# A change to a kernel

A Trainium2 kernel in raw Bass. Each change is traced through the code before it is run; then its result is given, and at the end why.

## The inputs

From the reference program:

~~~python
D_MODEL = 1024
BATCH = 1
SEQ = 512
DEPTH = 2
DEC_BATCH = 1
DEC_SEQ = 512
PAST_LEN = 128
MLA_HEADS = 8
MLA_NOPE = 64
MLA_ROPE = 32
MLA_V = 64
Q_LORA = 256
KV_LORA = 128
ROPE_THETA = 10000.0
Q_BLOCK = 128
GDN_HEADS = 8
GDN_DK = 64
GDN_DV = 64
CONV_WIDTH = 3
CHUNK = 64
D_FF = -(-8 * D_MODEL // (3 * 256)) * 256
NORM_EPS = 1e-6
MIX_WIDTH = MLA_HEADS * MLA_V + GDN_HEADS * GDN_DV
QKV_CH = GDN_HEADS * (2 * GDN_DK + GDN_DV)
IN_SPLITS = (Q_LORA, KV_LORA, MLA_ROPE, QKV_CH, GDN_HEADS * GDN_DV, 2 * GDN_HEADS, 2 * GDN_HEADS)
IN_COLS = sum(IN_SPLITS)
IN_SPLIT_POINTS = tuple(int(v) for v in np.cumsum(IN_SPLITS)[:-1])
kernel_name = "hymba_mla_gdn_bidir_encoder"
_drawn_inputs = setup_inputs
def setup_inputs(seed: int = 0) -> dict:
    key = jax.random.key(seed)
    ks = jax.random.split(key, 20)
    f32 = jnp.float32
    def w(k, shape, fan_in):
        return jax.random.normal(k, shape, f32) * (fan_in ** -0.5)
    def gain(k, shape):
        return 1.0 + 0.02 * jax.random.normal(k, shape, f32)
    dt = jnp.exp(jax.random.uniform(ks[12], (DEPTH, 2, GDN_HEADS), f32, math.log(1e-3), math.log(1e-1)))
    return {
        "x_prompt": jax.random.normal(ks[0], (BATCH, SEQ, D_MODEL), f32),
        "x_sample": jax.random.normal(ks[1], (DEC_BATCH, DEC_SEQ, D_MODEL), f32),
        "norm_attn": gain(ks[2], (DEPTH, D_MODEL)),
        "w_in": w(ks[3], (DEPTH, D_MODEL, IN_COLS), D_MODEL),
        "q_norm": gain(ks[4], (DEPTH, Q_LORA)),
        "w_q_up": w(ks[5], (DEPTH, Q_LORA, MLA_HEADS * (MLA_NOPE + MLA_ROPE)), Q_LORA),
        "kv_norm": gain(ks[6], (DEPTH, KV_LORA)),
        "w_kv_up": w(ks[7], (DEPTH, KV_LORA, MLA_HEADS * (MLA_NOPE + MLA_V)), KV_LORA),
        "conv_w": w(ks[8], (DEPTH, CONV_WIDTH, QKV_CH), CONV_WIDTH),
        "a_log": jnp.log(jax.random.uniform(ks[9], (DEPTH, 2, GDN_HEADS), f32, 1.0, 16.0)),
        "dt_bias": dt + jnp.log(-jnp.expm1(-dt)),
        "gdn_norm": gain(ks[10], (DEPTH, GDN_DV)),
        "w_out": w(ks[11], (DEPTH, MIX_WIDTH, D_MODEL), MIX_WIDTH),
        "norm_ffn": gain(ks[13], (DEPTH, D_MODEL)),
        "w_gate": w(ks[14], (DEPTH, D_MODEL, D_FF), D_MODEL),
        "w_up": w(ks[15], (DEPTH, D_MODEL, D_FF), D_MODEL),
        "w_down": w(ks[16], (DEPTH, D_FF, D_MODEL), D_FF),
        "norm_final": gain(ks[17], (D_MODEL,)),
    }
def setup_inputs(seed=0):
    import zlib
    import numpy as np
    out = dict(_drawn_inputs(seed))
    spreads = {}
    factors = {'q_norm': 8.0, 'kv_norm': 8.0, 'gdn_norm': 3.859, 'norm_ffn': 2.701, 'norm_final': 2.867}
    for name, (base, spread) in spreads.items():
        noise = np.random.default_rng([zlib.crc32(name.encode()), seed]).standard_normal(out[name].shape)
        drawn = base * np.exp(spread * noise) if base else spread * noise
        out[name] = __import__('jax').numpy.asarray(drawn.astype(out[name].dtype))
    for name, factor in factors.items():
        out[name] = (out[name] * factor).astype(out[name].dtype)
    return out
~~~

## The kernel

This version passes the check below. Parts that the changes do not touch are left out, as marked.

~~~python
from contextlib import ExitStack
import numpy as np
import concourse.bass as bass
from concourse import mybir
F32 = mybir.dt.float32
F32R = mybir.dt.float32r
ALU = mybir.AluOpType
ACT = mybir.ActivationFunctionType
AX_X = mybir.AxisListType.X
P = 128
D = 1024
KD = D // P
S = 512
NSEQ = 2
DEPTH = 2
HEADS = 8
NOPE, ROPE, DV = 64, 32, 64
QK = NOPE + ROPE
Q_LORA, KV_LORA = 256, 128
FF = 2816
NF = FF // P
EPS = 1e-6
ATT_SCALE = float(QK) ** -0.5
CH = 64
NCH = S // CH
PAIRS = HEADS // 2
# ... lines 27 to 30 left out
W_IN, W_Q, W_KV, W_OUT, W_GU, W_DOWN = 20, 2, 2, KD, 2 * NF, 3 * KD
B_Q = W_IN
B_KV = B_Q + W_Q
B_OUT = B_KV + W_KV
B_GU = B_OUT + W_OUT
B_DOWN = B_GU + W_GU
BLOCKS = B_DOWN + W_DOWN
BW = KD * P
T_Q = W_IN
T_KN = T_Q + HEADS
T_V = T_KN + HEADS
T_OUT = T_V + S // P
T_GU = T_OUT + KD
T_DOWN = T_GU + 2 * NF
TILES = T_DOWN + KD
# ... lines 46 to 54 stand in the diff
def constants():
    t = np.arange(CH)
    cols, at = [], {}
    def add(name, m):
        full = np.zeros((P, m.shape[1]), np.float32)
# ... lines 60 to 89 left out
    pos = np.arange(S, dtype=np.float32)
# ... lines 91 to 99 left out
def build(nc, xT, w_in, w_q, w_kv, w_out, w_gu, w_down, par, gfin, const, out):
    _, at = constants()
    with ExitStack() as ctx:
        base = 17536
        total = (229344 - base) // 4
        pos = 0
        def take(name, shape, dt=F32):
            nonlocal pos
            n = int(np.prod(shape[1:]))
            assert pos + n <= total, (name, pos + n, total)
            t = nc.alloc_sbuf_tensor_at(name, shape, dt, offset=base + 4 * pos)
            pos += (n + 7) // 8 * 8
            return t
# ... lines 113 to 120 left out
        PAR = take("PAR", [P, NPAR])
        GFIN = take("GFIN", [P, KD])
        NEGA = take("NEGA", [P, 1])
        stat = take("stat", [P, 4, 4])
        sq = take("sq", [P, 2, S])
        rstd = take("rstd", [P, S])
        tmp = take("tmp", [P, 2, S])
        region = pos
        PRJ = take("PRJ", [P, W_IN, S])
        O = PRJ[:, 0:4, :]
# ... lines 131 to 136 stand in the diff
        VS = take("VS", [P, 2, S // P, DV])
        here, pos = pos, h_at + PAIRS * S
        RT = take("RT", [P, 2, S])
        pos = here
        pos = work
        PEXP = take("PEXP", [P, 2, S])
        PT = take("PT", [P, S // P, S])
        pos = work
# ... lines 145 to 150 stand in the diff
            g["r"] = take(f"r{d}", [P, BD])
            g["dtm"], g["db"] = g["r"][:, 0:SW], g["r"][:, SW:]
            g["ssc"] = take(f"ssc{d}", [P, BD])
            g["wk"], g["mt"] = g["ssc"][:, 0:SW], g["ssc"][:, SW:]
            g["rr"] = take(f"rr{d}", [P, 2 * SW])
            g["dte"] = take(f"dte{d}", [P, 2 * SW])
            g["kq"] = take(f"kq{d}", [P, PAIRS, 2, CH])
# ... lines 158 to 161 left out
            here, pos = pos, h_at + (d * KD + PAIRS) * S
            for n in ("kc", "vc", "kbe", "st"):
                g[n] = take(f"{n}{d}", [P, BD])
            pos = here
# ... lines 166 to 168 left out
        pos = region
# ... lines 170 to 172 left out
        def c(name, rows=slice(0, P)):
            a, n = at[name]
            return C[rows, a:a + n]
# ... lines 176 to 189 left out
        bank = [ctx.enter_context(nc.psum_tensor(f"bank{i}", [P, S], F32)) for i in range(8)]
        ss_bank = bank[7]
        def sem(name):
            return ctx.enter_context(nc.semaphore(name))
        const_loaded, x_loaded, par_loaded = sem("const_loaded"), sem("x_loaded"), sem("par_loaded")
        out_written = [sem("out_written0"), sem("out_written1")]
        w_loaded = [sem("w_loaded0"), sem("w_loaded1")]
        w_hi, w_lo, down_part = sem("w_hi_ready"), sem("w_lo_ready"), sem("down_part_used")
        sq_ready, sq_used, ln_ready, rstd_ready = (
            sem("sq_ready"), sem("sq_used"), sem("ln_ready"), sem("rstd_ready"))
        tmp_ready, hi_ready, lo_ready = sem("tmp_ready"), sem("hi_ready"), sem("lo_ready")
        tile_ready = sem("tile_ready")
        tile_free = [sem("tile_free0"), sem("tile_free1")]
        conv_step, silu_ready = sem("conv_step"), sem("silu_ready")
        krope_parts, krope_ready = sem("krope_parts"), sem("krope_ready")
        qrope_parts, qrope_ready = sem("qrope_parts"), sem("qrope_ready")
        head_staged = sem("head_staged")
        sc_ready, max_ready, bias_ready, exp_ready, rsum_ready, prob_ready = (
            sem("scores_ready"), sem("max_ready"), sem("bias_ready"), sem("exp_ready"), sem("rsum_ready"),
            sem("prob_ready"))
        pt_psum, pt_ready, yhi_ready, ylo_ready = (
            sem("pt_psum_ready"), sem("pt_ready"), sem("yhi_ready"),
            sem("ylo_ready"))
# ... lines 213 to 218 stand in the diff
                   "mt_at nat_psum kv masked b1_psum y_psum y_ready z_psum zt_psum t_ready tt_ready ks_psum r_ready vn_psum "
                   "vn_ready su_psum o_psum scaled state_new o_added").split()
        gs = [{n: sem(f"{n}{d}") for n in per_dir} for d in range(2)]
        B = [bank[0:3] + bank[6:7], bank[3:6] + bank[7:8]]
        def wait_x(e, it, half):
            for b in range(2):
                e.wait_ge(tile_free[b], it * (TILES // 2) + (half * (T_GU // 2) + 1))
        def wait_tile_out(e, it, t):
            e.wait_ge(tile_free[t % 2], it * (TILES // 2) + (t // 2 + 2))
        def alone(e):
            e.sem_inc(idle[str(e.engine)], 1)
        block = ctx.enter_context(nc.Block())
        @block.sync
        def _(e):
# ... lines 233 to 239 left out
            with e.Fori(0, DEPTH) as L, e.Fori(0, NSEQ) as s:
                it = L * NSEQ + s
                wait_x(e, it, 0)
                e.dma_start(PAR[:, :], par[bass.ds(L, 1), :, :].rearrange("o p n -> p (o n)")).then_inc(par_loaded, 16)
                def load(b, slot, src, width):
                    e.wait_ge(w_lo, it * BLOCKS + (b + 1))
                    e.dma_start(Wraw[:, slot, 0:width], src).then_inc(w_loaded[slot], 16)
# ... lines 247 to 266 left out
            for s in range(NSEQ):
                for k in range(KD):
                    e.wait_ge(fin_ready, s * KD + k + 1)
                    e.dma_start(out[s, k], tmp[:, k % 2, :]).then_inc(out_written[k % 2], 16)
            for slot in range(2):
                e.wait_ge(out_written[slot], 16 * NSEQ * KD // 2)
        @block.scalar
        def _(e):
            e.wait_ge(const_loaded, 32)
            e.wait_ge(x_loaded, 16 * NSEQ)
            def square(inp, q0, k):
                e.wait_ge(sq_used, q0 + (k + 1 + (k == 0)))
                alone(e)
                e.activation(sq[:, k % 2, :], inp, ACT.Square).then_inc(sq_ready, 1)
            def root(n0, n, q0, k, width):
                e.wait_ge(sq_used, q0 + (k + 2))
                e.activation(rstd[:, :], ss_bank[:, :], ACT.Ln, scale=1.0 / width, bias=c("eps"))\
                    .then_inc(ln_ready, 1)
                e.wait_ge(ln_ready, n0 + (n + 2))
                e.activation(rstd[:, :], rstd[:, :], ACT.Exp, scale=-0.5).then_inc(rstd_ready, 1)
            with e.Fori(0, DEPTH) as L, e.Fori(0, NSEQ) as s:
                it = e.snap(L * NSEQ + s)
                n0, q0, l0, m0 = it * SUMS, it * SQUARES, it * SPLITS, it * TMPS
                b0, t0 = it * BLOCKS, it * TILES
                def split_w(b, slot, width, used):
                    e.wait_ge(w_loaded[slot], b0 * 8 + ((b - slot) * 8 + 16))
                    if used is not None:
                        e.wait_ge(used[0], used[1])
                    e.activation(Whi[:, slot, 0:width], Wraw[:, slot, 0:width], ACT.Copy).then_inc(w_hi, 1)
                def after_tile(t):
                    return tile_ready, t0 + (t + 1)
                def split_tmp(l, dst):
                    e.wait_ge(tmp_ready, m0 + (l + 1))
                    e.activation(dst, tmp[:, l % 2, :], ACT.Copy).then_inc(hi_ready, 1)
                wait_x(e, it, 0)
                for b in range(2):
                    split_w(b, b, BW, None)
                for k in range(KD):
                    square(x_tile(s, k), q0, k)
                root(n0, 0, q0, KD, D)
                for k in range(KD):
                    split_tmp(k, H_hi[:, k, :])
                for t in range(W_IN):
                    b = t + 2
                    split_w(b, b % 2, BW, after_tile(t))
                    if PT_Q <= t < PT_Z:
                        wait_tile_out(e, it, t)
# ... lines 314 to 330 stand in the diff
                split_w(B_KV, 0, S, after_tile(T_Q + 3))
                split_w(B_KV + 1, 1, S, after_tile(T_Q + 7))
                split_w(B_OUT, 0, BW, after_tile(T_KN + 7))
                for t in range(T_V, T_V + S // P):
                    e.wait_ge(tile_ready, t0 + (t + 1))
                    e.activation(V[:, t - T_V, :], bank[t % 2][:, :], ACT.Copy).then_inc(tile_free[t % 2], 1)
                split_w(B_OUT + 1, 1, BW, after_tile(T_V + 3))
                with e.Fori(0, PAIRS) as hp:
                    for odd in range(2):
# ... lines 340 to 345 left out
                        for j in range(4):
# ... lines 347 to 349 left out
                            e.activation(PEXP[:, j % 2, :], bank[2 + j % 2][:, :], ACT.Exp, bias=stat[:, j, 1:2],
                                         scale=ATT_SCALE, accum_out=stat[:, j, 2:3]).then_inc(exp_ready, 1)
# ... lines 352 to 354 left out
                    e.wait_ge(pv_done[1], it * PAIRS + hp + 2)
                    alone(e)
                    e.activation(tile_of(H_hi, hp), bank[6][:, :], ACT.Copy).then_inc(yhi_ready, 1)
                e.wait_ge(par_loaded, it * 16 + 16)
                e.wait_ge(g_zero, it + 1)
                e.activation(G2[0:16, 0, :], PRJ[0:16, PT_MISC, :], ACT.Abs, bias=PAR[0:16, C_DT:C_DT + 1])\
# ... lines 361 to 377 stand in the diff
                e.wait_ge(gt_ready, it + 1)
                e.wait_ge(l2_ready, it * 8 + 8)
                def chunk_of(d, n):
                    return (NCH - 1) - n if d else n
                def stage_cols(d, n):
                    for to, fr in ((4, 8), (12, 0)):
                        e.activation(gdn[d]["col"][:, to:to + 4],
                                     GT[:, bass.ds(chunk_of(d, n), 1), fr + d * 4:fr + d * 4 + 4]
                                     .rearrange("p o g -> p (o g)"), ACT.Copy).then_inc(gs[d]["staged"], 1)
                def stage_kq(d, n):
                    for i, t in enumerate((PT_K, PT_Q)):
                        e.activation(gdn[d]["kq"][:, :, i, :], PRJ[:, t:t + PAIRS, bass.ds(chunk_of(d, n) * CH, CH)],
                                     ACT.Copy)
                def stage_diagonal(d, n, nm, t):
# ... lines 392 to 395 left out
                    cp.then_inc(gs[d]["kv_staged"], 1)
                def decays(st):
                    for d in range(2):
                        g, q = gdn[d], gs[d]
                        e.wait_ge(q["decay_psum"], st + 1)
                        e.activation(g["dte"][:, :], B[d][3][:, :], ACT.Exp).then_inc(q["decay_exp"], 1)
                        e.wait_ge(q["beta_psum"], st + 1)
                        e.activation(g["col"][:, 0:4], B[d][1][:, SW:SW + 4], ACT.Exp)
                        e.activation(g["col"][:, 8:12], B[d][1][:, SW + 4:SW + 8], ACT.Exp).then_inc(q["cols_exp"], 1)
# ... lines 405 to 433 left out
                for d in range(2):
                    g, q = gdn[d], gs[d]
                    e.wait_ge(q["o_added"], it * NCH + 1)
                    e.wait_ge(q["state_new"], it * (NCH + 1) + 1)
                    alone(e)
                    stage_cols(d, 0)
                for d in range(2):
                    stage_kq(d, 0)
                    stage_diagonal(d, 0, "kc", PT_K)
                    stage_diagonal(d, 0, "vc", PT_V)
                decays(it * NCH)
# ... lines 445 to 457 stand in the diff
                    for j in range(2):
                        split_w(i + (B_OUT + 2 + j), j, BW, after_tile(i + (T_OUT + j)))
                wait_x(e, it, 1)
                for k in range(KD):
                    square(x_tile(s, k), q0, Q_FFN + k)
                root(n0, N_FFN, q0, Q_FFN + KD, D)
                for k in range(KD):
                    split_tmp(L_FFN + k, H_hi[:, k, :])
                def gate_up(f, last):
                    for j in range(2):
                        fj = f + j
                        for m in range(2):
# ... lines 470 to 473 left out
                            if m == 0:
                                e.activation(SG[:, j, :], bank[0][:, :], ACT.Silu).then_inc(tile_free[0], 1)
                        e.wait_ge(tile_free[1], it * (TILES // 2) + (fj + (T_GU // 2 + 2)))
                        alone(e)
                        e.activation(tile_of(A_hi, fj) if not last else A_hi[:, fj, :],
                                     tmp[:, (L_A + j) % 2, :], ACT.Copy).then_inc(hi_ready, 1)
# ... lines 480 to 504 left out
            for s in range(NSEQ):
                q0 = DEPTH * NSEQ * SQUARES + s * KD
# ... lines 507 to 512 left out
        def _(e):
            e.wait_ge(const_loaded, 32)
            with e.Fori(0, DEPTH) as L, e.Fori(0, NSEQ) as s:
                it = e.snap(L * NSEQ + s)
                l0, b0, t0 = it * SPLITS, it * BLOCKS, it * TILES
                def low_w(b, slot, width):
                    e.wait_ge(w_hi, b0 + (b + 1))
                    e.tensor_tensor(Wlo[:, slot, 0:width], Wraw[:, slot, 0:width],
                                    Whi[:, slot, 0:width].bitcast(F32), ALU.subtract).then_inc(w_lo, 1)
                def low_tmp(l, parity, dst, hi):
                    e.wait_ge(hi_ready, l0 + (l + 1))
                    e.tensor_tensor(dst, tmp[:, parity, :], hi.bitcast(F32), ALU.subtract).then_inc(lo_ready, 1)
                for b in range(2):
# ... lines 526 to 537 stand in the diff
                    low_w(B_OUT + b, b, BW)
                wait_tile_out(e, it, T_V + 2)
                wait_tile_out(e, it, T_V + 3)
                e.wait_ge(qrope_ready, it * HEADS + HEADS)
                alone(e)
                with e.Fori(0, PAIRS) as hp:
                    for odd in range(2):
                        e.wait_ge(pv_done[odd], it * PAIRS + hp + 1)
                        alone(e)
                        e.tensor_copy(RT[0:QK, odd, :], tile_of(QH, hp * 2 + odd, slice(0, QK))).then_inc(head_staged, 1)
                        e.tensor_copy(VS[:, odd, :, :], V[:, :, bass.ds((hp * 2 + odd) * DV, DV)])\
                            .then_inc(head_staged, 1)
                e.wait_ge(ylo_ready, it * PAIRS + PAIRS + 1)
                alone(e)
                e.memset(G[0:48, :], 0.0).then_inc(g_zero, 1)
                e.wait_ge(gate_step, it * 5 + 5)
                e.wait_ge(decay_step, it * 3 + 3)
                alone(e)
                e.memset(O, 0.0).then_inc(o_zero, 1)
                for d in range(2):
                    for n in ("kc", "vc", "st"):
                        ms = e.memset(gdn[d][n][:, :], 0.0)
                    ms.then_inc(gs[d]["state_new"], 1)
                def decay_rhs(st):
                    for d in range(2):
                        g, q = gdn[d], gs[d]
                        e.wait_ge(q["staged"], st * 2 + 2)
                        e.tensor_tensor(pairs(g["rr"][:, 0:SW]), spread(g["col"][:, 12:16], PAIRS),
                                        each(c(f"upto{d}")), ALU.mult).then_inc(q["decay_rhs"], 1)
                        e.tensor_tensor(pairs(g["rr"][:, SW:]), spread(g["col"][:, 4:8], PAIRS),
                                        each(c("eye_pair")), ALU.mult).then_inc(q["decay_rhs"], 1)
                def step(n, last):
                    st = e.snap(it * NCH + n)
                    for l in range(LEVELS):
                        for d in range(2):
# ... lines 573 to 580 left out
                            e.tensor_tensor(halves(g["ml"][:, l % 2, :]), twice(g["mt"]),
                                            join.to_broadcast([P, PAIRS, 2, CH]), ALU.mult).then_inc(q["masked"], 1)
                    for d in range(2):
# ... lines 584 to 588 left out
                        e.tensor_tensor(pairs(g["ssc"][:, :]), pairs(g["st"][:, :]),
                                        spread(g["col"][:, 8:12], PAIRS, P), ALU.mult).then_inc(q["scaled"], 1)
# ... lines 591 to 620 left out
                with e.Fori(1, KD // 2) as half:
                    j = half * 2
                    for jj in range(2):
                        for r in range(3):
                            low_w(j * 3 + (B_DOWN + 3 * jj + r), (3 * jj + r) % 2, DOWN_K[r] * P)
        @block.vector
        def _(e):
            e.wait_ge(const_loaded, 32)
            e.wait_ge(x_loaded, 16 * NSEQ)
            with e.Fori(0, DEPTH) as L, e.Fori(0, NSEQ) as s:
                it = e.snap(L * NSEQ + s)
# ... lines 632 to 641 stand in the diff
                for k in range(KD):
                    normalise(x_tile(s, k), PAR[:, C_NA + k:C_NA + k + 1], 0, k)
                for t in range(PT_Z):
                    e.wait_ge(tile_ready, t0 + (t + 1))
                    pb, free = bank[t % 2], tile_free[t % 2]
                    if t < PT_Q:
                        e.tensor_copy(PRJ[:, t, :], pb[:, :]).then_inc(free, 1)
                        continue
                    w = [PAR[:, C_CONV + 3 * (t - PT_Q) + i:C_CONV + 3 * (t - PT_Q) + i + 1] for i in range(3)]
                    y = PRJ[:, t, :]
                    e.tensor_scalar(y, pb[:, :], w[1], None, ALU.mult).then_inc(conv_step, 1)
                    e.wait_ge(conv_step, it * 24 + (2 * (t - PT_Q) + 1))
                    e.scalar_tensor_tensor(y[:, 1:S], pb[:, 0:S - 1], w[0], y[:, 1:S], ALU.mult, ALU.add)\
                        .then_inc(conv_step, 1)
# ... lines 656 to 664 stand in the diff
                    .then_inc(krope_parts, 1)
                e.wait_ge(krope_parts, it * 3 + 2)
                e.tensor_tensor(r0, r0, r1, ALU.add).then_inc(krope_parts, 1)
                e.wait_ge(krope_ready, it + 1)
                for h in range(HEADS):
                    t = T_Q + h
                    pb = bank[t % 2]
                    e.wait_ge(tile_ready, t0 + (t + 1))
                    if h:
                        e.wait_ge(qrope_ready, it * HEADS + h)
                    e.tensor_tensor(r0, pb[64:96, :], c("rope", slice(64, 96)), ALU.mult).then_inc(qrope_parts, 1)
                    e.tensor_tensor(r1, pb[96:128, :], c("rope", slice(96, 128)), ALU.mult).then_inc(qrope_parts, 1)
                    e.tensor_copy(QH[0:64, h, :], pb[0:64, :]).then_inc(tile_free[t % 2], 1)
                    e.wait_ge(qrope_parts, it * 16 + (2 * h + 2))
                    e.tensor_tensor(QH[64:96, h, :], r0, r1, ALU.add).then_inc(qrope_ready, 1)
                for h in range(HEADS):
                    t = T_KN + h
                    e.wait_ge(tile_ready, t0 + (t + 1))
                    e.tensor_copy(KH[0:64, h, :], bank[t % 2][0:64, :]).then_inc(tile_free[t % 2], 1)
                with e.Fori(0, PAIRS) as hp:
                    for odd in range(2):
                        h4 = (it * HEADS + hp * 2 + odd) * 4
                        def maximum(j):
# ... lines 688 to 691 left out
                            e.tensor_scalar(stat[:, j, 1:2], stat[:, j, 0:1], -ATT_SCALE, None, ALU.mult)\
                                .then_inc(bias_ready, 1)
                        maximum(0)
                        for j in range(4):
                            if j < 3:
                                maximum(j + 1)
                            e.wait_ge(exp_ready, h4 + (j + 1))
                            e.reciprocal(stat[:, j, 3:4], stat[:, j, 2:3]).then_inc(rsum_ready, 1)
                            e.wait_ge(rsum_ready, h4 + (j + 1))
                            e.tensor_scalar(PEXP[:, j % 2, :], PEXP[:, j % 2, :], stat[:, j, 3:4], None, ALU.mult)\
                                .then_inc(prob_ready, 1)
# ... lines 703 to 712 stand in the diff
                e.tensor_scalar(G[0:16, :], G2[0:16, 1, :], NEGA[0:16, 0:1], -1.0, ALU.mult, ALU.mult)\
# ... lines 714 to 721 stand in the diff
                        g, q = gdn[d], gs[d]
                        e.wait_ge(q["decay_exp"], st + 1)
                        e.tensor_tensor(pairs(g["dtm"]), pairs(g["dte"][:, 0:SW]), each(c(f"upto{d}")), ALU.mult)\
                            .then_inc(q["dtm"], 1)
                    for d in range(2):
                        g, q = gdn[d], gs[d]
                        e.wait_ge(q["cols_exp"], st + 1)
                        e.wait_ge(q["dtm"], st + 1)
                        e.tensor_tensor(g["db"], g["dtm"], B[d][1][:, 0:SW], ALU.mult).then_inc(q["db"], 1)
                def step(n, last):
                    st = e.snap(it * NCH + n)
                    chunk = [n, (NCH - 1) - n]
                    for d in range(2):
                        g, q = gdn[d], gs[d]
                        e.wait_ge(q["state_new"], st + it + 1)
                        e.tensor_tensor(g["wk"], g["dte"][:, SW:], B[d][1][:, 0:SW], ALU.mult).then_inc(q["db"], 1)
# ... lines 738 to 788 left out
                    for d in range(2):
# ... lines 790 to 794 left out
                        e.wait_ge(gs[1 - d]["o_added"], st + (1 + d))
                        alone(e)
                        oc = O[:, :, bass.ds(chunk[d] * CH, CH)]
                        e.tensor_tensor(oc, oc, pairs(B[d][0][:, 0:SW]), ALU.add).then_inc(q["o_added"], 1)
                decays(it * NCH)
                e.wait_ge(o_zero, it + 1)
                alone(e)
# ... lines 802 to 810 stand in the diff
                    if t == 0:
                        wait_tile_out(e, it, W_IN - 2)
                        wait_tile_out(e, it, W_IN - 1)
                    e.tensor_tensor(tmp[:, (L_Y + t) % 2, :], O[:, t, :], PRJ[:, PT_Z + t, :], ALU.mult)\
                        .then_inc(tmp_ready, 1)
                def residual(t, b, k):
                    e.wait_ge(tile_ready, t0 + t + 1)
                    xt = X[:, bass.ds(s, 1), bass.ds(k, 1), :].rearrange("p o k t -> p (o k t)")
                    e.tensor_tensor(xt, xt, bank[b][:, :], ALU.add).then_inc(tile_free[b], 1)
                with e.Fori(0, KD // 2) as half:
# ... lines 821 to 826 left out
                with e.Fori(0, NF // 2) as half:
                    f = half * 2
                    for j in range(2):
                        e.wait_ge(tile_ready, t0 + ((f + j) * 2 + (T_GU + 2)))
                        e.wait_ge(tile_free[0], it * (TILES // 2) + (f + j + (T_GU // 2 + 2)))
                        tmp_free(f + (L_A + j))
                        e.tensor_tensor(tmp[:, (L_A + j) % 2, :], SG[:, j, :], bank[1][:, :], ALU.mult)\
                            .then_inc(tile_free[1], 1)
# ... lines 835 to 839 left out
            for s in range(NSEQ):
                for k in range(KD):
                    n = s * KD + k
                    e.wait_ge(rstd_ready, DEPTH * NSEQ * SUMS + s + 1)
                    if n == 0:
                        e.wait_ge(lo_ready, DEPTH * NSEQ * SPLITS + 2)
                    if n >= 2:
                        e.wait_ge(out_written[k % 2], 16 * (n // 2))
                    e.scalar_tensor_tensor(tmp[:, k % 2, :], X[:, s, k, :], GFIN[:, k:k + 1], rstd[:, :],
                                           ALU.mult, ALU.mult).then_inc(fin_ready, 1)
        @block.tensor
        def _(e):
            e.wait_ge(const_loaded, 32)
            def sum_squares(ones, n_idx, q_idx, k, slot, first, last):
                e.wait_ge(sq_ready, q_idx + (k + 1))
                if first:
                    e.wait_ge(ln_ready, n_idx + 1)
                e.matmul(ss_bank[:, :], ones, sq[:, slot, :], start=first, stop=last).then_inc(sq_used, 1)
            with e.Fori(0, DEPTH) as L, e.Fori(0, NSEQ) as s:
                it = e.snap(L * NSEQ + s)
                n0, q0, l0 = it * SUMS, it * SQUARES, it * SPLITS
                b0, t0 = it * BLOCKS, it * TILES
                def bank_free(t, b):
                    e.wait_ge(tile_free[b], it * (TILES // 2) + ((t - b) // 2 + 1))
                def weights(b):
                    e.wait_ge(w_lo, b0 + (b + 3))
                def three(out_, w, a, first, last):
                    e.matmul(out_, w[0], a[0], start=first, stop=False)
                    e.matmul(out_, w[0], a[1], start=False, stop=False)
# ... lines 869 to 891 stand in the diff
                    if h % PAIRS == 0:
                        weights(B_Q + slot)
                    bank_free(t, t % 2)
                    for k in range(2):
                        mm = three(bank[t % 2][:, :], w_part(slot, k * S + (h % PAIRS) * P, P),
                                   (QN_hi[:, k, :], QN_lo[:, k, :]), k == 0, k == 1)
                    mm.then_inc(tile_ready, 1)
                weights(B_KV)
                for h in range(HEADS):
                    t = T_KN + h
                    bank_free(t, t % 2)
                    three(bank[t % 2][0:64, :], w_part(0, h * NOPE, NOPE), (QN_hi[:, 2, :], QN_lo[:, 2, :]),
                          True, True).then_inc(tile_ready, 1)
                weights(B_KV + 1)
                for k in range(S // P):
# ... lines 907 to 910 left out
                    three(bank[t % 2][:, :], lat, wv, True, True).then_inc(tile_ready, 1)
# ... lines 912 to 915 left out
                with e.Fori(0, PAIRS) as hp:
                    for odd in range(2):
# ... lines 918 to 926 left out
                        def turn(j):
# ... lines 928 to 930 left out
                            for k in range(4):
                                mm = e.transpose(bank[4 + j % 2][:, k * P:(k + 1) * P],
                                                 PEXP[:, j % 2, k * P:(k + 1) * P], c("eye"))
                            mm.then_inc(pt_psum, 1)
# ... lines 935 to 940 left out
                        e.wait_ge(pt_ready, h4 + 4)
                        if not odd:
                            e.wait_ge(ylo_ready, it * PAIRS + hp + 1)
                        for k in range(4):
# ... lines 945 to 950 stand in the diff
                for n in range(NCH):
                    for p in range(2):
# ... lines 953 to 960 stand in the diff
                        rr = rhs[:, p * w:(p + 1) * w] if rhs.shape[1] > w else rhs
                        mm = e.matmul(dst[:, p * w:(p + 1) * w], lhs[:, p * P:(p + 1) * P], rr,
                                      start=start, stop=stop)
                    return mm
                def decays(st):
                    for d in range(2):
                        g, q = gdn[d], gs[d]
                        e.wait_ge(q["decay_rhs"], st * 2 + 2)
                        alone(e)
# ... lines 970 to 978 left out
                def step(n, last):
# ... lines 980 to 987 left out
                    for d in range(2):
                        g, q = gdn[d], gs[d]
                        e.wait_ge(q["o_added"], st + 1)
# ... lines 991 to 1030 left out
                    if not last:
                        for d in range(2):
                            e.wait_ge(gs[d]["mt_at"], st * 2 + 2)
                        decays(st + 1)
                    for d in range(2):
# ... lines 1036 to 1041 left out
                        for p in range(PAIRS):
                            w = slice(p * P, (p + 1) * P)
                            t = slice(p * CH, (p + 1) * CH)
                            e.matmul(B[d][0][:, t], g["st"][:, w], g["qg"][:, t], start=True, stop=False)
                            mm = e.matmul(B[d][0][:, t], g["vn"][:, w], g["at"][:, t], start=False, stop=True)
                        mm.then_inc(q["o_psum"], 1)
                decays(it * NCH)
                for d in range(2):
                    betas(d)
# ... lines 1051 to 1075 stand in the diff
                    for j in range(2):
                        e.wait_ge(tile_free[j], it * (TILES // 2) + (i + (T_DOWN // 2 + 1)))
                        k0 = 0
                        for r, nk in enumerate(DOWN_K):
                            weights(i * 6 + (B_DOWN + 3 * j + r))
                            for k in range(nk):
                                mm = three(bank[j][:, :], w_part((3 * j + r) % 2, k * P, P),
                                           (A_hi[:, k0 + k, :], A_lo[:, k0 + k, :]), k0 + k == 0, k0 + k == NF - 1)
                            mm.then_inc(tile_ready if r == 2 else down_part, 1)
                            k0 += nk
            for s in range(NSEQ):
                n0, q0 = DEPTH * NSEQ * SUMS + s, DEPTH * NSEQ * SQUARES + s * KD
# ... lines 1088 to 1134 left out
~~~

## The check

Each version is built for the chip and then run in the instruction-level simulator with its race detector on. The run must end, and the outputs must be finite and agree with the reference within bounds. A version can fail by a data race, a semaphore race, a deadlock, NaN or inf, wrong values, a read of memory that it has not written, or a refusal by the build. The simulator fills memory that was never written with NaN and refuses most reads of bytes that still belong to an earlier tile.

## Change 1, to the kernel above

~~~diff
--- before.py
+++ after.py
@@ -46,9 +46,10 @@
 L_LAT, L_Y, L_FFN, L_A = KD, KD + 3, KD + 7, 2 * KD + 7
 SPLITS = L_A + NF
 TMPS = L_A
-N_LAT, N_L2, N_Y, N_FFN, SUMS = 1, 3, 11, 15, 16
-Q_LAT, Q_L2, Q_Y, Q_FFN, SQUARES = KD, KD + 3, KD + 11, KD + 15, 2 * KD + 15
+N_FFN, SUMS = 1, 2
+Q_FFN, SQUARES = KD, 2 * KD
 PT_QLAT, PT_KVLAT, PT_MISC, PT_Q, PT_K, PT_V, PT_Z = 0, 2, 3, 4, 8, 12, 16
+LAT_SQ_AT, LAT_SUM_AT = 6, 10
 ROW_B = 32
 C_NA, C_NF, C_QN, C_KVN, C_CONV, C_DT, C_ALOG, C_GN = 0, 8, 16, 18, 19, 55, 56, 57
 NPAR = 58
@@ -131,6 +132,9 @@
         work = pos
         QN_hi = take("QN_hi", [P, 3, S], F32R)
         QN_lo = take("QN_lo", [P, 3, S], F32R)
+        here = pos
+        LAT = take("LAT", [P, 5, S])
+        pos = here
         KH = take("KH", [QK, HEADS, S])
         QH = take("QH", [QK, HEADS, S])
         V = take("V", [P, S // P, HEADS * DV])
@@ -145,6 +149,10 @@
         GT = take("GT", [P, NCH, 16])
         G = take("G", [P, S])
         G2 = take("G2", [P, 2, S])
+        here = pos
+        SQ8 = take("SQ8", [P, 8, S])
+        RS8 = take("RS8", [P, 8, S])
+        pos = here
         gdn = []
         for d in range(2):
             g = {n: take(f"{n}{d}", [P, SW]) for n in "qg at".split()}
@@ -213,6 +221,9 @@
         pv_done = [sem("pv_done_even"), sem("pv_done_odd")]
         g_zero, gate_step, decay_step = sem("g_zero"), sem("gate_step"), sem("decay_step")
         gt_psum, gt_ready, l2_ready, o_zero = sem("gt_psum_ready"), sem("gt_ready"), sem("l2_ready"), sem("o_zero")
+        lat_sq, lat_sum, lat_ln, lat_rstd = sem("lat_sq_ready"), sem("lat_sum_ready"), sem("lat_ln"), sem("lat_rstd_ready")
+        head_sq, head_sum, head_ln, head_rstd = (
+            sem("head_sq_ready"), sem("head_sum_ready"), sem("head_ln"), sem("head_rstd_ready"))
         gated_step, fin_ready = sem("gated_step"), sem("fin_ready")
         idle = {str(x.engine): sem(f"idle_{i}") for i, x in enumerate((nc.tensor, nc.vector, nc.scalar, nc.gpsimd))}
         per_dir = ("staged kv_staged decay_rhs decay_psum beta_psum decay_exp cols_exp dtm db kbe_qg kk_psum "
@@ -314,17 +325,23 @@
                         e.activation(PRJ[:, t, :], PRJ[:, t, :], ACT.Silu).then_inc(silu_ready, 1)
                     elif t >= PT_Z:
                         e.activation(PRJ[:, t, :], bank[t % 2][:, :], ACT.Silu).then_inc(tile_free[t % 2], 1)
-                for t in range(PT_Q):
-                    wait_tile_out(e, it, t)
-                for k in range(2):
-                    square(PRJ[:, PT_QLAT + k, :], q0, Q_LAT + k)
-                e.wait_ge(tmp_ready, m0 + KD)
-                root(n0, N_LAT, q0, Q_LAT + 2, Q_LORA)
-                for k in range(2):
-                    split_tmp(L_LAT + k, QN_hi[:, k, :])
-                square(PRJ[:, PT_KVLAT, :], q0, Q_LAT + 2)
-                root(n0, N_LAT + 1, q0, Q_LAT + 3, KV_LORA)
-                split_tmp(L_LAT + 2, QN_hi[:, 2, :])
+                    if t == LAT_SQ_AT:
+                        for k in range(3):
+                            wait_tile_out(e, it, PT_QLAT + k)
+                        for k in range(3):
+                            e.activation(LAT[:, k, :], PRJ[:, PT_QLAT + k, :], ACT.Square).then_inc(lat_sq, 1)
+                    elif t == LAT_SUM_AT + 1:
+                        for i, width in enumerate((Q_LORA, KV_LORA)):
+                            e.wait_ge(lat_sum, it * 2 + (i + 1))
+                            e.activation(LAT[:, 3 + i, :], bank[6 + i][:, :], ACT.Ln, scale=1.0 / width, bias=c("eps"))\
+                                .then_inc(lat_ln, 1)
+                        e.wait_ge(lat_ln, it * 2 + 2)
+                        e.activation(LAT[:, 3:5, :], LAT[:, 3:5, :], ACT.Exp, scale=-0.5).then_inc(lat_rstd, 1)
+                    elif t == W_IN - 3:
+                        for k in range(2):
+                            split_tmp(L_LAT + k, QN_hi[:, k, :])
+                    elif t == W_IN - 2:
+                        split_tmp(L_LAT + 2, QN_hi[:, 2, :])
                 e.wait_ge(krope_parts, it * 3 + 3)
                 e.activation(KH[64:96, :, :], RT[64:96, 0:1, :].to_broadcast([ROPE, HEADS, S]), ACT.Copy)\
                     .then_inc(krope_ready, 1)
@@ -361,17 +378,21 @@
                     .then_inc(gate_step, 1)
                 e.wait_ge(gate_step, it * 5 + 1)
                 e.activation(G2[0:16, 0, :], G2[0:16, 0, :], ACT.Exp, scale=-1.0).then_inc(gate_step, 1)
-                e.wait_ge(gate_step, it * 5 + 2)
+                e.activation(NEGA[0:16, :], PAR[0:16, C_ALOG:C_ALOG + 1], ACT.Exp).then_inc(gate_step, 1)
+                e.activation(G[32:48, :], PRJ[32:48, PT_MISC, :], ACT.Sigmoid).then_inc(gate_step, 1)
+                e.wait_ge(gate_step, it * 5 + 4)
                 e.activation(G2[0:16, 0, :], G2[0:16, 0, :], ACT.Ln, bias=c("ones")[0:16, 0:1])\
                     .then_inc(gate_step, 1)
-                e.activation(NEGA[0:16, :], PAR[0:16, C_ALOG:C_ALOG + 1], ACT.Exp).then_inc(gate_step, 1)
-                e.activation(G[32:48, :], PRJ[32:48, PT_MISC, :], ACT.Sigmoid).then_inc(gate_step, 1)
-                e.wait_ge(silu_ready, it * 12 + 12)
-                for t in range(8):
-                    square(PRJ[:, PT_Q + t, :], q0, Q_L2 + t)
-                    if t:
-                        e.wait_ge(l2_ready, it * 8 + t)
-                    root(n0, N_L2 + t, q0, Q_L2 + t + 1, 1)
+                def head_norms(done, n, b0, width):
+                    for t in range(n):
+                        e.wait_ge(head_sum, it * 12 + (done + t + 1))
+                        e.activation(RS8[:, t, :], bank[b0 + t][:, :], ACT.Ln, scale=1.0 / width, bias=c("eps"))\
+                            .then_inc(head_ln, 1)
+                    for t in range(0, n, 2):
+                        e.wait_ge(head_ln, it * 12 + (done + t + 2))
+                        e.activation(RS8[:, t:t + 2, :], RS8[:, t:t + 2, :], ACT.Exp, scale=-0.5)\
+                            .then_inc(head_rstd, 1)
+                head_norms(0, 8, 0, 1)
                 e.wait_ge(gt_psum, it + 1)
                 e.activation(GT[:, :, :].rearrange("p n g -> p (n g)"), bank[2][:, 0:NCH * 16], ACT.Copy)\
                     .then_inc(gt_ready, 1)
@@ -445,13 +466,8 @@
                 with e.Fori(0, NCH - 1) as n:
                     step(n, False)
                 step(NCH - 1, True)
-                for d in range(2):
-                    e.wait_ge(gs[d]["o_added"], it * NCH + NCH + 1)
+                head_norms(8, 4, 2, DV)
                 for t in range(4):
-                    square(O[:, t, :], q0, Q_Y + t)
-                    if t:
-                        e.wait_ge(gated_step, it * 4 + t)
-                    root(n0, N_Y + t, q0, Q_Y + t + 1, DV)
                     split_tmp(L_Y + t, H_hi[:, 4 + t, :])
                 with e.Fori(0, W_OUT // 2) as half:
                     i = half * 2
@@ -526,12 +542,14 @@
                     low_w(b, b, BW)
                 for k in range(KD):
                     low_tmp(k, k % 2, H_lo[:, k, :], H_hi[:, k, :])
-                with e.Fori(0, W_IN // 2) as half:
+                with e.Fori(0, W_IN // 2 - 1) as half:
                     i = half * 2
                     for j in range(2):
                         low_w(i + (2 + j), j, BW)
                 for k in range(3):
                     low_tmp(L_LAT + k, (L_LAT + k) % 2, QN_lo[:, k, :], QN_hi[:, k, :])
+                for j in range(2):
+                    low_w(W_IN + j, j, BW)
                 for b in range(2):
                     low_w(B_KV + b, b, S)
                 for b in range(2):
@@ -632,10 +650,12 @@
                 n0, l0, t0 = it * SUMS, it * SPLITS, it * TILES
                 def tmp_free(l):
                     e.wait_ge(lo_ready, l0 + (l + 1 + (isinstance(l, int) and l == 0)))
-                def normalise(inp, gain, n, l):
-                    e.wait_ge(rstd_ready, n0 + (n + 1))
+                def normalise(inp, gain, n, l, scale=None):
+                    if scale is None:
+                        scale = rstd[:, :]
+                        e.wait_ge(rstd_ready, n0 + (n + 1))
                     tmp_free(l)
-                    e.scalar_tensor_tensor(tmp[:, l % 2, :], inp, gain, rstd[:, :], ALU.mult, ALU.mult)\
+                    e.scalar_tensor_tensor(tmp[:, l % 2, :], inp, gain, scale, ALU.mult, ALU.mult)\
                         .then_inc(tmp_ready, 1)
                 wait_x(e, it, 0)
                 e.wait_ge(par_loaded, it * 16 + 16)
@@ -656,9 +676,12 @@
                     e.wait_ge(conv_step, it * 24 + (2 * (t - PT_Q) + 2))
                     e.scalar_tensor_tensor(y[:, 0:S - 1], pb[:, 1:S], w[2], y[:, 0:S - 1], ALU.mult, ALU.add)\
                         .then_inc(free, 1)
+                e.wait_ge(lat_rstd, it + 1)
                 for k in range(2):
-                    normalise(PRJ[:, PT_QLAT + k, :], PAR[:, C_QN + k:C_QN + k + 1], N_LAT, L_LAT + k)
-                normalise(PRJ[:, PT_KVLAT, :], PAR[:, C_KVN:C_KVN + 1], N_LAT + 1, L_LAT + 2)
+                    normalise(PRJ[:, PT_QLAT + k, :], PAR[:, C_QN + k:C_QN + k + 1], None, L_LAT + k, LAT[:, 3, :])
+                normalise(PRJ[:, PT_KVLAT, :], PAR[:, C_KVN:C_KVN + 1], None, L_LAT + 2, LAT[:, 4, :])
+                e.wait_ge(tile_ready, t0 + W_IN)
+                alone(e)
                 r0, r1 = RT[64:96, 0, :], RT[64:96, 1, :]
                 e.tensor_tensor(r0, PRJ[64:96, PT_MISC, :], c("rope", slice(64, 96)), ALU.mult).then_inc(krope_parts, 1)
                 e.tensor_tensor(r1, PRJ[96:128, PT_MISC, :], c("rope", slice(96, 128)), ALU.mult)\
@@ -703,10 +726,16 @@
                     e.wait_ge(yhi_ready, it * PAIRS + hp + 1)
                     e.tensor_tensor(tile_of(H_lo, hp), bank[6][:, :], tile_of(H_hi, hp).bitcast(F32), ALU.subtract)\
                         .then_inc(ylo_ready, 1)
+                e.wait_ge(silu_ready, it * 12 + 12)
+                e.wait_ge(ylo_ready, it * PAIRS + PAIRS + 1)
+                alone(e)
+                for t in range(8):
+                    y = PRJ[:, PT_Q + t, :]
+                    e.tensor_tensor(SQ8[:, t, :], y, y, ALU.mult).then_inc(head_sq, 1)
                 e.wait_ge(g_zero, it + 1)
                 e.tensor_scalar(G2[0:16, 1, :], PRJ[0:16, PT_MISC, :], PAR[0:16, C_DT:C_DT + 1], 0.0, ALU.add, ALU.max)\
                     .then_inc(decay_step, 1)
-                e.wait_ge(gate_step, it * 5 + 4)
+                e.wait_ge(gate_step, it * 5 + 5)
                 e.wait_ge(decay_step, it * 3 + 1)
                 e.tensor_tensor(G2[0:16, 1, :], G2[0:16, 1, :], G2[0:16, 0, :], ALU.add).then_inc(decay_step, 1)
                 e.wait_ge(decay_step, it * 3 + 2)
@@ -714,8 +743,8 @@
                     .then_inc(decay_step, 1)
                 for t in range(8):
                     y = PRJ[:, PT_Q + t, :]
-                    e.wait_ge(rstd_ready, n0 + (N_L2 + t + 1))
-                    e.scalar_tensor_tensor(y, y, CH ** -0.5 if t < PAIRS else 1.0, rstd[:, :], ALU.mult, ALU.mult)\
+                    e.wait_ge(head_rstd, it * 6 + (t // 2 + 1))
+                    e.scalar_tensor_tensor(y, y, CH ** -0.5 if t < PAIRS else 1.0, RS8[:, t, :], ALU.mult, ALU.mult)\
                         .then_inc(l2_ready, 1)
                 def decays(st):
                     for d in range(2):
@@ -802,9 +831,14 @@
                 with e.Fori(0, NCH - 1) as n:
                     step(n, False)
                 step(NCH - 1, True)
+                for d in range(2):
+                    e.wait_ge(gs[d]["o_added"], it * NCH + NCH + 1)
+                alone(e)
                 for t in range(4):
-                    e.wait_ge(rstd_ready, n0 + (N_Y + t + 1))
-                    e.scalar_tensor_tensor(O[:, t, :], O[:, t, :], PAR[:, C_GN:C_GN + 1], rstd[:, :],
+                    e.tensor_tensor(SQ8[:, t, :], O[:, t, :], O[:, t, :], ALU.mult).then_inc(head_sq, 1)
+                for t in range(4):
+                    e.wait_ge(head_rstd, it * 6 + (4 + t // 2 + 1))
+                    e.scalar_tensor_tensor(O[:, t, :], O[:, t, :], PAR[:, C_GN:C_GN + 1], RS8[:, t, :],
                                            ALU.mult, ALU.mult).then_inc(gated_step, 1)
                     e.wait_ge(gated_step, it * 4 + (t + 1))
                     tmp_free(L_Y + t)
@@ -869,23 +903,31 @@
                     return e.matmul(out_, w[1], a[0], start=False, stop=last)
                 def w_part(slot, a, n):
                     return Whi[:, slot, a:a + n], Wlo[:, slot, a:a + n]
-                def dense(slot, b):
+                def dense(slot, b, k0=KD, split=None):
                     for k in range(KD):
+                        if k >= k0:
+                            e.wait_ge(lo_ready, l0 + (split + k + 3))
                         mm = three(bank[b][:, :], w_part(slot, k * P, P), (H_hi[:, k, :], H_lo[:, k, :]),
                                    k == 0, k == KD - 1)
                     return mm
                 for k in range(KD):
                     sum_squares(c("ones"), n0, q0, k, k % 2, k == 0, k == KD - 1)
-                e.wait_ge(lo_ready, l0 + (KD + 2))
+                def dense_pair(i, b, t, k0=KD, split=None):
+                    for j in range(2):
+                        weights(i * 2 + (b + j))
+                        e.wait_ge(tile_free[j], it * (TILES // 2) + (i + (t // 2 + 1)))
+                        dense(j, j, KD if j else k0, split).then_inc(tile_ready, 1)
+                dense_pair(0, 0, 0, 0, 0)
+                with e.Fori(1, LAT_SUM_AT // 2) as i:
+                    dense_pair(i, 0, 0)
+                e.wait_ge(lat_sq, it * 3 + 3)
                 alone(e)
-                with e.Fori(0, W_IN // 2) as i:
-                    for j in range(2):
-                        weights(i * 2 + j)
-                        e.wait_ge(tile_free[j], it * (TILES // 2) + (i + 1))
-                        dense(j, j).then_inc(tile_ready, 1)
-                for k in range(2):
-                    sum_squares(c("ones"), n0 + N_LAT, q0, Q_LAT + k, (Q_LAT + k) % 2, k == 0, k == 1)
-                sum_squares(c("ones"), n0 + N_LAT + 1, q0, Q_LAT + 2, (Q_LAT + 2) % 2, True, True)
+                for k in range(3):
+                    mm = e.matmul(bank[6 + k // 2][:, :], c("ones"), LAT[:, k, :], start=k != 1, stop=k != 0)
+                    if k:
+                        mm.then_inc(lat_sum, 1)
+                with e.Fori(LAT_SUM_AT // 2, W_IN // 2) as i:
+                    dense_pair(i, 0, 0)
                 e.wait_ge(lo_ready, l0 + (L_LAT + 3 + 2))
                 for h in range(HEADS):
                     t, slot = T_Q + h, h // PAIRS
@@ -945,6 +987,16 @@
                             mm = e.matmul(bank[6][64 * odd:64 * odd + 64, :], VS[:, odd, k, :], PT[:, k, :],
                                           start=(k == 0), stop=(k == 3))
                         mm.then_inc(pv_done[odd], 1)
+                def head_sums(done, n, b0):
+                    for t in range(n):
+                        e.wait_ge(head_sq, it * 12 + (done + t + 1))
+                        alone(e)
+                        e.matmul(bank[b0 + t][:, :], c("ones_pair"), SQ8[:, t, :], start=True, stop=True)\
+                            .then_inc(head_sum, 1)
+                wait_tile_out(e, it, T_V + 2)
+                wait_tile_out(e, it, T_V + 3)
+                head_sums(0, 8, 0)
+                e.wait_ge(head_ln, it * 12 + 8)
                 e.wait_ge(decay_step, it * 3 + 3)
                 e.wait_ge(gate_step, it * 5 + 5)
                 alone(e)
@@ -953,8 +1005,6 @@
                         mm = e.matmul(bank[2][64 * p:64 * p + 64, n * 16:n * 16 + 16],
                                       G[0:48, n * CH:(n + 1) * CH], c(f"pick{p}", slice(0, 48)), start=True, stop=True)
                 mm.then_inc(gt_psum, 1)
-                for t in range(8):
-                    sum_squares(c("ones_pair"), n0 + N_L2 + t, q0, Q_L2 + t, (Q_L2 + t) % 2, True, True)
                 def heads(dst, lhs, rhs, start=True, stop=True):
                     w = dst.shape[1] // PAIRS
                     for p in range(PAIRS):
@@ -1051,25 +1101,16 @@
                 with e.Fori(0, NCH - 1) as n:
                     step(n, False)
                 step(NCH - 1, True)
-                for t in range(4):
-                    sum_squares(c("ones_pair"), n0 + N_Y + t, q0, Q_Y + t, (Q_Y + t) % 2, True, True)
-                e.wait_ge(lo_ready, l0 + (L_Y + 4 + 2))
+                head_sums(8, 4, 2)
                 e.wait_ge(ylo_ready, it * PAIRS + PAIRS + 1)
-                alone(e)
-                with e.Fori(0, W_OUT // 2) as i:
-                    for j in range(2):
-                        weights(i * 2 + (B_OUT + j))
-                        e.wait_ge(tile_free[j], it * (TILES // 2) + (i + (T_OUT // 2 + 1)))
-                        dense(j, j).then_inc(tile_ready, 1)
+                dense_pair(0, B_OUT, T_OUT, 4, L_Y - 4)
+                with e.Fori(1, W_OUT // 2) as i:
+                    dense_pair(i, B_OUT, T_OUT)
                 for k in range(KD):
                     sum_squares(c("ones"), n0 + N_FFN, q0, Q_FFN + k, (Q_FFN + k) % 2, k == 0, k == KD - 1)
-                e.wait_ge(lo_ready, l0 + (L_FFN + KD + 2))
-                alone(e)
-                with e.Fori(0, NF) as f:
-                    for j in range(2):
-                        weights(f * 2 + (B_GU + j))
-                        e.wait_ge(tile_free[j], it * (TILES // 2) + (f + (T_GU // 2 + 1)))
-                        dense(j, j).then_inc(tile_ready, 1)
+                dense_pair(0, B_GU, T_GU, 0, L_FFN)
+                with e.Fori(1, NF) as f:
+                    dense_pair(f, B_GU, T_GU)
                 e.wait_ge(lo_ready, l0 + (SPLITS + 2))
                 alone(e)
                 with e.Fori(0, KD // 2) as i:
~~~

### Trace

1. The diff, in order.
- Constants: SUMS becomes 2 and SQUARES 16; `LAT_SQ_AT`, `LAT_SUM_AT` are new.
- SBUF: `LAT` [P,5,S] over KH; `SQ8`, `RS8` [P,8,S] over the gdn tiles.
- Eight semaphores are added.
- Scalar: latent squares at t=6, Ln/Exp at t=11, latent splits at t=17 and 18; gate steps reordered; `head_norms` on banks 0–7, later 2–5.
- GpSimd: blocks 20 and 21 move behind the latent low halves.
- Vector: `scale` argument, a `tile_ready` wait before RT, squares into SQ8, scales from RS8.
- Tensor: `dense_pair` with per-k `lo_ready` waits; latent sums in banks 6 and 7; `head_sums`; several `alone` calls go.

2. Counts of the kept semaphores. `square` waits `q0 + (k + 1 + (k == 0))`, and `root` waits `q0 + (k + 2)`, so sq_used carries an offset of 2. First norm: 8 squares, root waits q0+10. FFN: Q_FFN=8, k=8 waits q0+9 (square 6 used, the same slot), last k=15 waits q0+16, root waits q0+18 = all 16. Next iteration starts at q0+16. The ln_ready offset is 1: FFN `sum_squares` waits n0+2, met by the first Ln. The tail uses `DEPTH * NSEQ * SUMS + s + 1`, which follows SUMS=2. Consistent.

3. Latent squares. At scalar t=6, `wait_tile_out(e, it, PT_QLAT + k)` covers tiles 0, 1, 2 before PRJ 0–2 is read. Three incs make lat_sq it*3+3. Tensor runs pair 0, pairs 1–4 (tiles 2–9), then waits that value. Matmuls: k=0 start, bank 6, no inc; k=1 stop, bank 6, inc; k=2 start and stop, bank 7, inc. The start clears bits only in its own bank, so bank 6's group is not disturbed. At t=11 scalar waits lat_sum 1, then 2; both Ln give lat_ln 2, and Exp waits it*2+2. Could t=11 block the tensor queue? Tiles up to 9 need weights split by t=7, so no cycle. Bank 7's earlier reader, the first root's Ln, precedes rstd, tmp and lo_ready, which `dense_pair(0, 0, 0, 0, 0)` awaited.

4. LAT bytes. QN_hi and QN_lo take 6S from `work`, so LAT sits at 6S–11S, inside KH (6S–14S). KH rows 64:96 are written by scalar after krope_parts 3. Vector incs that only after normalise reads of LAT and after `e.wait_ge(tile_ready, t0 + W_IN)`, so the tensor reads are finished as well. KH rows 0:64 wait on T_KN tiles, behind `lo_ready, l0 + (L_LAT + 3 + 2)`. LAT's first write lies behind wait_x and tile 0–6 completions, so the last iteration's FFN users are gone.

5. Is there a deadlock around t=17 to 19? Scalar t=17: split_w(19), evacuates tile 17, then waits tmp_ready for L_LAT. Vector gets there after tile 15 and lat_rstd; tmp_free(8) waits l0+9, already passed. GpSimd `Fori(0, W_IN // 2 - 1)` makes 9 trips: blocks 2–3 first, 18–19 last. It then takes the three latents. Scalar t=18 splits block 20; its load needs w_lo b+1 = 21, i.e. block 18 lowered, which is done. Normalise L_LAT+2 waits l0+11, which GpSimd's first latent supplies. Block 21's load needs block 19, done before the latents. Then GpSimd lowers 20 and 21. Tensor's tile 18 needs bank 0 from tile 16 and tile 19 bank 1 from tile 17, both freed earlier. No cycle.

6. RT lies at h_at+PAIRS*S, in H_hi 4–5, which tensor reads until tile 19. The latent splits no longer follow tile 19, so the order could have been lost; the added `tile_ready, t0 + W_IN` supplies it.

7. Gate reordering. Abs 1, Exp 2 (after waiting 1), NEGA 3, sigmoid 4, wait 4, Ln 5. Vector now waits 5 before adding G2[.,0], and NEGA is covered. GpSimd's O memset still waits gate 5 and decay 3, so PT_MISC has been read. The scalar's silu wait moved to vector; scalar's later PRJ reads follow l2_ready 8, itself behind silu_ready 12.

8. SQ8/RS8 space. GT, G, G2 take 3.25S from `work`; the pair ends at 19.25S. The MLA tiles reach 27S (6+8+8+4+1) and pass the assert. It fits.

9. First use of SQ8/RS8. They overlay PT, KH and QH. Vector waits `ylo_ready, it * PAIRS + PAIRS + 1`, after the last pv_done, so tensor has finished with them; GpSimd's QH staging precedes that. Head sums write banks 0–7: 0 and 1 are covered by `wait_tile_out` of T_V+2 and T_V+3; 2–6 have their attention readers before ylo; 7's reader precedes lat_rstd. The gate matmul reuses bank 2 only after head_ln it*12+8. Vector reads RS8 after head_rstd 1..4. The gdn tiles are first written by scalar after l2_ready 8, and GpSimd's after `staged`. kc, vc and st lie in the H area instead.

10. Second use. Vector waits both o_added at NCH+1, then squares O into SQ8[0:4]. Do gdn users remain? The last output matmul reads qg, at, vn and incs o_psum before o_added. The last state update lies in omitted lines 790–794 and 1036–1041; the printed `state_new` counts show one per step, and vector is the likely consumer of ssc and its PSUM term, before the output add. Not settled by print, but nothing printed contradicts it. Sums go to banks 2–5 at 9..12; head_ln reaches 12, head_rstd 5 and 6, and vector waits 4+t//2+1 = 5,5,6,6.

11. Output projection. `dense_pair(0, B_OUT, T_OUT, 4, L_Y - 4)` may write bank 0 before the Y splits. Bank 0's reader is the output add; tensor has already awaited head_sq 12, which vector incs afterwards. k=4 waits l0+L_Y+3, k=7 waits l0+L_Y+6, exactly split plus offset 2. H 0–3 is covered by ylo_ready. j=1 comes after j=0's waits.

12. First and FFN pairs: k waits l0+k+3 and l0+L_FFN+k+3; k=7 equals the old totals KD+2 and L_FFN+KD+2. The tile_free bases 0, 20 and 24 match the old ones. The loops continue from 1, so tile counts hold. GpSimd touches no PSUM, and new Vector operands are all SBUF.

13. Weighing: no printed access lacks an order and no count is off. The riskiest new access is SQ8 and banks 2–5 being overwritten after the chunk loop, closed by the two `o_added` waits, with the omitted last-step lines as the residual doubt. The forecast is a pass.

Verdict before the run: it passes the check (chance of passing: 82 in 100).

### Result

The version passed the check.

## Why change 1 passed

A near version failed with a data race:

~~~text
RaceCondition: Single-core race (core 0)
WRITE(RT_71) without proper synchronization with prior op READ(H_hi_50) which is PE instruction #480, but this WRITE is only synchronized with PE instructions through #443.
Prior Instruction I-3807 :  PE Matmult out=[dt.float32@bank1_set:[[512, 128], [1, 512]]] in=[dt.float32r@H_hi_50_set+2048:[[4096, 128], [1, 512]], dt.float32r@Whi_53_set+1536:[[2048, 128], [1, 128]]] start_tensor_calc=False stop_tensor_calc=False tile_size=(128, 128) tile_position=(0, 0) 
[cut]
~~~

From that version to this one:

~~~diff
--- before.py
+++ after.py
@@ -681,4 +681,6 @@
                     normalise(PRJ[:, PT_QLAT + k, :], PAR[:, C_QN + k:C_QN + k + 1], None, L_LAT + k, LAT[:, 3, :])
                 normalise(PRJ[:, PT_KVLAT, :], PAR[:, C_KVN:C_KVN + 1], None, L_LAT + 2, LAT[:, 4, :])
+                e.wait_ge(tile_ready, t0 + W_IN)
+                alone(e)
                 r0, r1 = RT[64:96, 0, :], RT[64:96, 1, :]
                 e.tensor_tensor(r0, PRJ[64:96, PT_MISC, :], c("rope", slice(64, 96)), ALU.mult).then_inc(krope_parts, 1)
@@ -915,5 +917,4 @@
                         weights(i * 2 + (b + j))
                         e.wait_ge(tile_free[j], it * (TILES // 2) + (i + (t // 2 + 1)))
-                        alone(e)
                         dense(j, j, KD if j else k0, split).then_inc(tile_ready, 1)
                 dense_pair(0, 0, 0, 0, 0)
~~~

The weakest point is `RT`, placed at `h_at + PAIRS * S`. This is the space of `H_hi` from k=4, which every dense input tile reads through tile 19.

In the passing kernel the latent squares followed all the input tiles. Tensor issued the latent `sum_squares` after the whole `W_IN` loop, and Vector's `normalise` waited on the resulting `rstd_ready`. This change moves the latent sums to `LAT_SUM_AT` (after tile 9). Scalar raises `lat_rstd` at t=11, after `split_w` has waited for tile 11, so it says nothing about tiles 12 to 19. Vector's conv loop waits only through tile 15. The last latent `normalise` reaches tile 17, because its `tmp_free` waits for GpSimd's first latent low half, which follows Scalar's split at t=17. Tiles 18 and 19 stay unordered. The added `e.wait_ge(tile_ready, t0 + W_IN)` restores the missing order before `r0` and `r1` are written.

The near version lacks that wait. Its message names a write of `RT_71` against a PE read of `H_hi_50_set+2048`. 2048 / 512 = 4, so that is k=4, into `bank1`, hence an odd tile. The write was synchronised only through PE #443, while the read is #480. The matmul counts name the tile: 8 sums of squares, 3 latent sums and 18 tiles of 24 matmuls make 443, the end of tile 17. Tile 19 then starts at #468, and its first matmul of k=4 is #480. The deciding rule comes from the message: a write needs a proven order after the prior read. The other hunk only drops an `alone(e)` in `dense_pair`, and the message does not point to it.

On a chip. No chip run of this version is shown, and a pass in the simulator leaves that open.

The trace in hindsight. The forecast was right. Step 6 decided it: it names `RT` over "H_hi 4–5", says the order "could have been lost", and closes it with the `tile_ready` wait. The message confirms both the overlay and the missing order.

Recounted: root waits q0+10 and q0+18; tile_free bases 0, 20, 24; LAT at 6S–11S; the pair ends at 19.25S; lo_ready waits L_Y+3 to L_Y+6.

Step 10 rested on left-out lines for the last readers of the gdn tiles before SQ8 is rewritten, and said so. The pass settles that doubt for the simulator only.

To carry over. When a reduction is moved earlier in the tile loop, check each later write that relied on its completion semaphore to prove the whole loop had finished. Above all, check a buffer that overlays the loop's matmul operand.
